# A change to a kernel

A Trainium2 kernel in Tile. Each change is traced through the code before it is run; then its result is given, and at the end why.

## The inputs

From the reference program:

~~~python
D_MODEL = 1024
BATCH = 1
SEQ = 512
DEPTH = 2
DEC_BATCH = 8
DEC_SEQ = 4
PAST_LEN = 4096
PAGE_SIZE = 128
N_MIXERS = 2
N_CONV_LAYERS = (DEPTH + 1) // 2
N_RET_LAYERS = DEPTH // 2
CONV_WIDTH = 3
N_HEADS = 4
QK_DIM = D_MODEL
HEAD_DK = QK_DIM // N_HEADS
V_DIM = 2 * D_MODEL
HEAD_DV = V_DIM // N_HEADS
RET_IN = 2 * QK_DIM + 2 * V_DIM
CHUNK = 128
D_FF = -(-8 * D_MODEL // (3 * 256)) * 256
RMS_EPS = 1e-6
GN_EPS = 1e-6
ROPE_BASE = 10000.0
kernel_name = "hybrid_shortconv_retention_decode_step"
_drawn_inputs = setup_inputs
def setup_inputs(seed: int = 0) -> dict:
    key = jax.random.key(seed)
    ks = jax.random.split(key, 16)
    nrm = jax.random.normal
    D = D_MODEL
    return {
        "x_prompt": nrm(ks[0], (BATCH, SEQ, D), jnp.float32),
        "x_sample": nrm(ks[1], (DEC_BATCH, DEC_SEQ, D), jnp.float32),
        "state_conv": nrm(ks[2], (N_CONV_LAYERS, DEC_BATCH, CONV_WIDTH - 1, D), jnp.float32),
        "state_ret": 0.5 * nrm(ks[3], (N_RET_LAYERS, DEC_BATCH, N_HEADS, HEAD_DK, HEAD_DV), jnp.float32),
        "norm_mix": 1.0 + 0.02 * nrm(ks[4], (DEPTH, D), jnp.float32),
        "norm_ffn": 1.0 + 0.02 * nrm(ks[5], (DEPTH, D), jnp.float32),
        "conv_w_in": nrm(ks[6], (N_CONV_LAYERS, D, 3 * D), jnp.float32) * D ** -0.5,
        "conv_w": nrm(ks[7], (N_CONV_LAYERS, CONV_WIDTH, D), jnp.float32) * CONV_WIDTH ** -0.5,
        "conv_w_out": nrm(ks[8], (N_CONV_LAYERS, D, D), jnp.float32) * D ** -0.5,
        "ret_w_in": nrm(ks[9], (N_RET_LAYERS, D, RET_IN), jnp.float32) * D ** -0.5,
        "ret_gn": 1.0 + 0.02 * nrm(ks[10], (N_RET_LAYERS, V_DIM), jnp.float32),
        "ret_w_out": nrm(ks[11], (N_RET_LAYERS, V_DIM, D), jnp.float32) * V_DIM ** -0.5,
        "ffn_w_gate": nrm(ks[12], (DEPTH, D, D_FF), jnp.float32) * D ** -0.5,
        "ffn_w_up": nrm(ks[13], (DEPTH, D, D_FF), jnp.float32) * D ** -0.5,
        "ffn_w_down": nrm(ks[14], (DEPTH, D_FF, D), jnp.float32) * D_FF ** -0.5,
        "final_norm": 1.0 + 0.02 * nrm(ks[15], (D,), jnp.float32),
    }
def setup_inputs(seed=0):
    import zlib
    import numpy as np
    out = dict(_drawn_inputs(seed))
    spreads = {}
    factors = {'norm_ffn': 3.157, 'ret_gn': 7.439, 'final_norm': 2.848}
    for name, (base, spread) in spreads.items():
        noise = np.random.default_rng([zlib.crc32(name.encode()), seed]).standard_normal(out[name].shape)
        drawn = base * np.exp(spread * noise) if base else spread * noise
        out[name] = __import__('jax').numpy.asarray(drawn.astype(out[name].dtype))
    for name, factor in factors.items():
        out[name] = (out[name] * factor).astype(out[name].dtype)
    return out
~~~

## The kernel

This version passes the check below. Parts that the changes do not touch are left out, as marked.

~~~python
from contextlib import ExitStack
import concourse.bass as bass
import concourse.tile as tile
from concourse import mybir
from concourse._compat import with_exitstack
F32 = mybir.dt.float32
F32R = mybir.dt.float32r
AF = mybir.ActivationFunctionType
ALU = mybir.AluOpType
P = 128
D = 1024
KT = D // P
SEQ = 512
NB = 8
DS = 4
NS = NB * DS
T = SEQ + NS
HT = T // 2
NH = 4
DV = 512
FF = 2816
FJ = FF // P
HJ = FJ // 2
KP = KT // 2
GROUP = 3
PAST = 4096
EPS = 1e-6
NCONST = 512 + 32 + 2 * P + 4 * P + 2
NVEC = 80
LATE = 3
MADE = [0, 4, 3, 7, 1, 5, 2, 6]
def _gamma(h):
    return 1.0 - 2.0 ** (-5.0 - h)
@with_exitstack
def hybrid_decode_kernel(ctx: ExitStack, tc: tile.TileContext, a: dict, o: dict):
    nc = tc.nc
    const = ctx.enter_context(tc.tile_pool(name="const", bufs=1))
    resid = ctx.enter_context(tc.tile_pool(name="resid", bufs=1))
    wts = ctx.enter_context(tc.tile_pool(name="wts", bufs=3))
    uid = [0]
    def nm(s):
        uid[0] += 1
        return f"{s}_{uid[0]}"
    ps = [None]
    def psum():
        return ps[0].tile([P, 2, 512], F32, tag="mm", name=nm("mm"))
    def phase(stack, name, pairs):
        ps[0] = stack.enter_context(tc.tile_pool(name=name, bufs=pairs, space=bass.MemoryType.PSUM))
    cb = const.tile([P, NCONST], F32, tag="cb", name="cb")
# ... lines 50 to 54 left out
    vec = const.tile([P, NVEC], F32, tag="vec", name="vec")
    ones = const.tile([P, P], F32, tag="ones", name="ones")
    nc.vector.memset(ones, 1.0)
    expo = const.tile([P, 8], F32, tag="expo", name="expo")
    nc.vector.memset(expo, -0.5)
    def g_mix(layer, kt):
        return vec[:, layer * KT + kt : layer * KT + kt + 1]
    def g_ffn(layer, kt):
        return vec[:, 16 + layer * KT + kt : 16 + layer * KT + kt + 1]
    def w_cv(j, kt):
        return vec[:, 32 + j * KT + kt : 32 + j * KT + kt + 1]
    def g_ret(i):
        return vec[:, 56 + i : 57 + i]
    def g_fin(kt):
        return vec[:, 72 + kt : 73 + kt]
    x = [resid.tile([P, T], F32, tag=f"x{k}", name=f"x{k}") for k in range(KT)]
    xh = [resid.tile([P, T], F32R, tag=f"xh{k}", name=f"xh{k}") for k in range(KT)]
    xl = [resid.tile([P, T], F32R, tag=f"xl{k}", name=f"xl{k}") for k in range(KT)]
    sqacc = resid.tile([P, T], F32, tag="sqacc", name="sqacc")
    sqlast = resid.tile([P, T], F32, tag="sqlast", name="sqlast")
    R = resid.tile([P, 2, HT], F32, tag="R", name="R")
    rN = resid.tile([P, 6], F32, tag="rN", name="rN")
    last_load = [None]
    def parts2(n, pool=None, tags=("wh", "wl")):
        return [(pool or wts).tile([P, n], F32R, tag=t, name=nm(t)) for t in tags]
    def load_piece(src, n, parts=1):
        w = wts.tile([P, n], F32, tag="w", name=nm("w"))
        wh, wl = parts2(n)
        def load(i):
            c = slice(i * n // parts, (i + 1) * n // parts)
            last_load[0] = nc.sync.dma_start(w[:, c], src[:, c])
            split(wh[:, c], wl[:, c], w[:, c])
        if parts > 1:
            return wh, wl, load
        load(0)
        return wh, wl
    def mm3(out, lh, ll, rh, rl, start, stop):
        nc.tensor.matmul(out, lh, rh, start=start, stop=False)
        nc.tensor.matmul(out, lh, rl, start=False, stop=False)
        nc.tensor.matmul(out, ll, rh, start=False, stop=stop)
    def project(pt, wh, wl, off, ah, al, first=True, last=True, ks=None, hfs=(0, 1)):
        ks = list(ks or range(len(ah)))
        for k in ks:
            c = slice(off + k * P, off + (k + 1) * P)
            for i, (w, act) in enumerate(((wh, ah), (wh, al), (wl, ah))):
                for hf in hfs:
                    nc.tensor.matmul(
                        pt[:, hf, :HT],
                        w[:, c],
                        act[k][:, hf * HT : (hf + 1) * HT],
                        start=(first and k == ks[0] and i == 0),
                        stop=(last and k == ks[-1] and i == 2),
                    )
    def halves(t):
        return t.rearrange("p (a b) -> p a b", a=2)
    def split(dh, dl, src):
        nc.scalar.activation(dh, src, AF.Copy)
        nc.vector.tensor_sub(dl, src, dh.bitcast(F32))
    def split_x(kt, gain):
        nc.scalar.activation(xh[kt], x[kt], AF.Copy, scale=gain)
        nc.vector.scalar_tensor_tensor(
            xl[kt], x[kt], gain, xh[kt].bitcast(F32), op0=ALU.mult, op1=ALU.subtract
        )
    def square_sum(kt, pool, tag="sq", bufs=2, c=slice(0, T), first=0, last=KT - 1):
        if kt == first:
            nc.scalar.activation(sqacc[:, c], x[kt][:, c], AF.Square)
        elif kt == last:
            nc.scalar.activation(sqlast[:, c], x[kt][:, c], AF.Square)
        else:
            sq = pool.tile([P, T], F32, tag=tag, name=nm("sq"), bufs=bufs)
            nc.scalar.activation(sq[:, c], x[kt][:, c], AF.Square)
            nc.gpsimd.tensor_tensor(sqacc[:, c], sqacc[:, c], sq[:, c], op=ALU.add)
    def rsqrt(out, var, n):
        nc.vector.tensor_scalar_add(out, var, EPS)
        nc.gpsimd.tensor_tensor(out, out, expo[: out.shape[0], :n], op=ALU.pow)
    def rms_scale(sample=False):
        pt = psum()
        ms = pt[:, 0, 496:502]
        cols = [slice(tt * P, (tt + 1) * P) for tt in range(4)] + [slice(T - P, T), slice(SEQ, T)]
        for tt in range(6 if sample else 5):
            for w, sq in enumerate((sqacc, sqlast)):
                lhs = sq[:, cols[tt]]
                nc.tensor.matmul(
                    ms[: lhs.shape[1], tt : tt + 1], lhs, mean_w[:, 0:1], start=(w == 0), stop=(w == 1)
                )
        rsqrt(rN[:, :5], ms[:, :5], 5)
        if sample:
            rsqrt(rN[:NS, 5:6], ms[:NS, 5:6], 1)
        diag = sqlast
        for tt in range(4):
            nc.vector.tensor_scalar_mul(diag[:, tt * P : (tt + 1) * P], ident, rN[:, tt : tt + 1])
        nc.vector.tensor_scalar_mul(diag[:, SEQ:], ident[:, P - NS :], rN[:, 4:5])
        for hf in range(2):
            nc.tensor.matmul(
                pt[:, hf, :HT], ones, diag[:, hf * HT : (hf + 1) * HT], start=True, stop=True
            )
        nc.scalar.activation(R, pt[:, :, :HT], AF.Copy)
    last_residual = [None]
    def residual(kt, pt):
        last_residual[0] = nc.vector.tensor_add(halves(x[kt]), halves(x[kt]), pt[:, :, :HT])
    with ExitStack() as c0:
        phase(c0, "ps0", 4)
        tp = c0.enter_context(tc.tile_pool(name="cv", bufs=2))
        one = c0.enter_context(tc.tile_pool(name="cv1", bufs=1))
        fs = one.tile([P, KT, NB, 6], F32, tag="fs", name="fs")
        cs = one.tile([P, KT, 18], F32, tag="cs", name="cs")
        R2 = one.tile([P, 2, HT], F32, tag="R2", name="R2")
        yh = [one.tile([P, T], F32R, tag=f"yh{k}", name=f"yh{k}") for k in range(KT)]
        yl = [one.tile([P, T], F32R, tag=f"yl{k}", name=f"yl{k}") for k in range(KT)]
        st = one.tile([P, KT, NB, 2], F32, tag="st", name="st")
        def start():
            nc.sync.dma_start(vec, a["vec"])
            pieces = [load_piece(a["cvin"][j], KT * P, parts=2) for j in range(3)]
            for kt in range(KT):
                nc.sync.dma_start(x[kt], a["xT"][kt])
# ... lines 170 to 174 left out
            nc.sync.dma_start(st, a["st"])
            nc.gpsimd.tensor_copy(fs[:, :, :, 0:2], st)
            for kt in range(KT):
                square_sum(kt, tp)
            pts = [psum() for _ in range(3)]
            for kt in range(KT):
                for p, pt in zip(pieces, pts):
                    project(pt, p[0], p[1], 0, xh, xl, kt == 0, kt == KT - 1, ks=[kt])
            rms_scale()
            nc.vector.tensor_mul(R2, R, R)
            return pts
        for f in range(KT):
            if f == 0:
                pts = start()
            else:
                pts = []
                for j in range(3):
                    wh, wl = load_piece(a["cvin"][3 * f + j], KT * P)
                    pt = psum()
                    project(pt, wh, wl, 0, xh, xl)
                    pts.append(pt)
            pb, pc, ph = pts
            bR = tp.tile([P, 2, HT], F32, tag="bR", name=nm("bR"))
            nc.vector.tensor_mul(bR, pb[:, :, :HT], R)
            cR = tp.tile([P, 2, HT], F32, tag="cR", name=nm("cR"))
            nc.vector.tensor_mul(cR, pc[:, :, :HT], R2)
            u = tp.tile([P, 2 + T], F32, tag="u", name=nm("u"))
            nc.gpsimd.memset(u[:, 0:2], 0.0)
            nc.vector.tensor_mul(halves(u[:, 2:]), cR, ph[:, :, :HT])
            nc.gpsimd.tensor_copy(
                fs[:, f, :, 2:6], u[:, 2 + SEQ :].rearrange("p (b s) -> p b s", b=NB)
            )
            y = tp.tile([P, T], F32, tag="y", name=nm("y"))
# ... lines 208 to 210 left out
            for j in (1, 2):
                nc.vector.scalar_tensor_tensor(
                    y[:, :SEQ], u[:, j : j + SEQ], w_cv(j, f), y[:, :SEQ], op0=ALU.mult, op1=ALU.add
                )
                nc.vector.scalar_tensor_tensor(
                    ys, fs[:, f, :, j : j + 4], w_cv(j, f), ys, op0=ALU.mult, op1=ALU.add
                )
            nc.gpsimd.tensor_copy(cs[:, f, 0:2], u[:, SEQ : SEQ + 2])
            nc.gpsimd.tensor_copy(
                cs[:, f, 2:18].rearrange("p (b s) -> p b s", b=NB), fs[:, f, :, 4:6]
            )
            by = tp.tile([P, T], F32, tag="by", name=nm("by"))
            nc.vector.tensor_mul(by, y, bR.rearrange("p a b -> p (a b)"))
            split(yh[f], yl[f], by)
        nc.gpsimd.dma_start(o["conv"], cs)
        for n in range(KT):
            wh, wl = load_piece(a["cvout"][n], KT * P)
            pt = psum()
            project(pt, wh, wl, 0, yh, yl)
            residual(n, pt)
            split_x(n, g_ffn(0, n))
            square_sum(n, tp)
    def combine(f):
        nc.gpsimd.tensor_tensor(f[:, 4, :], f[:, 1, :], f[:, 0, :], op=ALU.subtract)
        nc.vector.tensor_sub(f[:, 5, :], f[:, 3, :], f[:, 4, :])
        nc.gpsimd.tensor_tensor(f[:, 1, :], f[:, 3, :], f[:, 1, :], op=ALU.subtract)
        nc.vector.tensor_sub(f[:, 6, :], f[:, 2, :], f[:, 5, :])
    def weights7(src1, src2, sw):
        n = KP * P
        w3, w1 = [wts.tile([P, 2 * n], F32, tag="w", name=nm("w")) for _ in range(2)]
        w2 = sw.tile([P, 2 * n], F32, tag="w2", name=nm("w2"))
        w4 = sw.tile([P, n], F32, tag="w4", name=nm("w4"))
        last_load[0] = nc.sync.dma_start(w3, src2)
        last_load[0] = nc.sync.dma_start(w1, src1)
        a11, a12, a21, a22 = w1[:, :n], w1[:, n:], w3[:, :n], w3[:, n:]
        s2, s1 = w2[:, :n], w2[:, n:]
        nc.gpsimd.tensor_tensor(s1, a21, a22, op=ALU.add)
        nc.vector.tensor_sub(s2, s1, a11)
        nc.gpsimd.tensor_tensor(a21, a11, a21, op=ALU.subtract)
        nc.vector.tensor_sub(w4, a12, s2)
        p1 = parts2(2 * n)
        split(*p1, w1)
        p2 = parts2(2 * n, sw, ("h2", "l2"))
        split(*p2, w2)
        p3 = parts2(2 * n)
        split(*p3, w3)
        p4 = parts2(n, sw, ("h4", "l4"))
        split(*p4, w4)
        def part(p, at):
            return [t[:, at * n : (at + 1) * n] for t in p]
        return {
            1: part(p1, 0), 2: part(p1, 1), 6: part(p2, 0), 5: part(p2, 1),
            7: part(p3, 0), 4: part(p3, 1), 3: part(p4, 0),
        }
    OPERAND = {1: 0, 2: 2, 3: 3, 4: 6, 5: 4, 6: 5, 7: 1}
    class Job:
        def __init__(self, srcs, oh, ol, sw, take):
            self.srcs, self.oh, self.ol, self.sw, self.take = srcs, oh, ol, sw, take
        def prepare(self):
            self.w = weights7(*self.srcs, self.sw)
        def product(self, out, which, first):
            wh, wl = self.w[which]
            at, n = OPERAND[which], len(self.oh)
            for k in range(n):
                c = slice(k * P, (k + 1) * P)
                for i, (w, b) in enumerate(((wh, self.oh), (wh, self.ol), (wl, self.oh))):
                    nc.tensor.matmul(
                        out, w[:, c], b[k][:, at, :],
                        start=(first and k == 0 and i == 0), stop=(k == n - 1 and i == 2),
                        skip_group_check=True,
                    )
        def begin(self):
            pt = psum()
            self.a, self.b = pt[:, 0, :HT], pt[:, 1, :HT]
            self.product(self.a, 1, True)
            self.take("u1", self.a)
        def middle(self):
            self.product(self.a, 6, False)
            self.take("u2", self.a)
            self.c = psum()[:, 0, :HT]
            self.product(self.c, 5, True)
            self.product(self.b, 2, True)
            self.take("c11", self.b)
            self.product(self.a, 7, False)
            self.take("u3", self.a)
            self.take("c22", self.c)
        def end(self):
            self.product(self.a, 4, False)
            self.take("c21", self.a)
            self.product(self.c, 3, False)
            self.take("c12", self.c)
    def run(jobs, after):
        jobs[0].prepare()
        jobs[0].begin()
        for i, job in enumerate(jobs):
            nxt = jobs[i + 1] if i + 1 < len(jobs) else None
            if nxt is not None:
                nxt.prepare()
            job.middle()
            if nxt is not None:
                nxt.begin()
            job.end()
            after(i)
    def summed(dst, finish):
        def take(what, src):
            d = dst()
            at = {"1": d[:, 0, :HT], "2": d[:, 0, HT:], "3": d[:, 1, HT:]}
            if what[0] == "u":
                nc.scalar.activation(at[what[1]], src, AF.Copy)
            elif what != "c21":
                d = at[{"c11": "1", "c12": "2", "c22": "3"}[what]]
                nc.vector.tensor_add(d, d, src)
            finish(what, src)
        return take
    def ffn(layer, next_gain):
        with ExitStack() as c1:
            if layer == 0:
                phase(c1, "ps1", 4)
            else:
                phase(ctx, "ps3", 4)
            tp = c1.enter_context(tc.tile_pool(name=f"ff{layer}", bufs=2))
            sw = c1.enter_context(tc.tile_pool(name=f"sw{layer}", bufs=1))
            one = c1.enter_context(tc.tile_pool(name=f"ffo{layer}", bufs=1))
            oh = [one.tile([P, 7, HT], F32R, tag=f"oh{i}", name=nm("oh")) for i in range(KP)]
            ol = [one.tile([P, 7, HT], F32R, tag=f"ol{i}", name=nm("ol")) for i in range(KP)]
            def hidden(m):
                s = m % KP
                return (xh[s], xh[s + KP]), (xl[s], xl[s + KP])
            def tail(m, g, u):
                hs, ls = hidden(m)
                for i in range(2):
                    split(hs[i], ls[i], u[:, i, :])
            def first_pair():
                pts, ks = [], list(range(KT))
                for q in range(2):
                    ws = [load_piece(a["ffgu"][layer, 2 * j + q], KT * P) for j in (0, HJ)]
                    pts += [psum() for _ in ws]
                    for part in (ks[:KP], ks[KP:]) if q == 0 else (ks,):
                        for (wh, wl), pt in zip(ws, pts[-2:]):
                            project(pt, wh, wl, 0, xh, xl, part[0] == ks[0], part[-1] == ks[-1], ks=part)
                    if q == 0:
                        rms_scale()
                g = tp.tile([P, 2, T], F32, tag="g", name=nm("g"))
                u = tp.tile([P, 2, T], F32, tag="u", name=nm("u"))
                for i in range(2):
                    nc.vector.tensor_mul(halves(g[:, i, :]), pts[i][:, :, :HT], R)
                    nc.scalar.activation(g[:, i, :], g[:, i, :], AF.Silu)
                for i in range(2):
                    nc.vector.tensor_mul(halves(u[:, i, :]), pts[2 + i][:, :, :HT], R)
                    nc.gpsimd.tensor_tensor(u[:, i, :], u[:, i, :], g[:, i, :], op=ALU.mult)
                tail(0, g, u)
            def gate_up(m):
                made = {}
                def tile2(tag):
                    if tag not in made:
                        made[tag] = tp.tile([P, 2, T], F32, tag=tag, name=nm(tag))
                    return made[tag]
                def gate(what, src):
                    g = tile2("g")
                    if what == "c21":
                        nc.scalar.activation(g[:, 1, :HT], src, AF.Silu)
                    elif what == "c22":
                        nc.scalar.activation(g[:, 1, HT:], g[:, 1, HT:], AF.Silu)
                    elif what == "c12":
                        nc.scalar.activation(g[:, 0, :], g[:, 0, :], AF.Silu)
                def up(what, src):
                    g, u = tile2("g"), tile2("u")
                    if what == "c21":
                        nc.vector.tensor_mul(u[:, 1, :HT], src, g[:, 1, :HT])
                    elif what == "c22":
                        nc.gpsimd.tensor_tensor(u[:, 1, HT:], u[:, 1, HT:], g[:, 1, HT:], op=ALU.mult)
                    elif what == "c12":
                        nc.gpsimd.tensor_tensor(u[:, 0, :], u[:, 0, :], g[:, 0, :], op=ALU.mult)
                        tail(m, g, u)
                return [
                    Job(
                        [a["ffgu"][layer, 2 * j + q] for j in (m, m + HJ)], oh, ol, sw,
                        summed(lambda tag="gu"[q]: tile2(tag), (gate, up)[q]),
                    )
                    for q in range(2)
                ]
            def group_acts(ms):
                hl = [hidden(m) for m in ms]
                return [h[i] for i in range(2) for h, _ in hl], [l[i] for i in range(2) for _, l in hl]
            def group_weights(n, ms):
                c = slice(ms[0] * P, (ms[-1] + 1) * P)
                w = wts.tile([P, 2, len(ms) * P], F32, tag="w", name=nm("w"))
                for i in range(2):
                    last_load[0] = nc.sync.dma_start(w[:, i, :], a["ffdn"][layer, i * KT + n][:, c])
                wh, wl = parts2(2 * len(ms) * P)
                split(wh, wl, w.rearrange("p a b -> p (a b)"))
                return wh, wl
            def down(ms, order):
                ah, al = group_acts(ms)
                held = {m % KP for m in ms}
                for n in order:
                    wh, wl = group_weights(n, ms)
                    pt = psum()
                    project(pt, wh, wl, 0, ah, al)
                    residual(n, pt)
                    if ms[-1] == HJ - 1:
                        if next_gain is not None and n % KP not in held:
                            split_x(n, next_gain(n))
                        square_sum(n, tp, "g", 2, first=order[0], last=made_in[-1])
                if next_gain is not None and ms[-1] == HJ - 1:
                    for n in order:
                        if n % KP in held:
                            split_x(n, next_gain(n))
            made_in = MADE if layer == 0 else list(range(KT))
            first_pair()
            groups = [list(range(m, min(m + GROUP, HJ))) for m in range(0, HJ, GROUP)]
            jobs = [job for m in range(1, HJ) for job in gate_up(m)]
            def after(i):
                m = i // 2 + 1
                if i % 2 and m % GROUP == 0:
                    down(groups[m // GROUP - 1], range(KT))
            for k in range(KP):
                f = one.tile([P, 7, HT], F32, tag="f", name=nm("f"))
                for i in range(2):
                    nc.vector.scalar_tensor_tensor(
                        f[:, 2 * i : 2 * i + 2, :], halves(x[k + i * KP]), g_ffn(layer, k + i * KP), R,
                        op0=ALU.mult, op1=ALU.mult,
                    )
                combine(f)
                split(oh[k], ol[k], f)
            run(jobs, after)
            last = groups[-1]
            late = LATE if layer == 1 else 0
            down(last, made_in[: KT - late])
            if layer == 1:
                final(last, group_acts(last), group_weights, one, tp)
    def final(ms, acts, group_weights, one, tp):
        ah, al = acts
        ws = [group_weights(n, ms) for n in range(KT - LATE, KT)]
        y6 = one.tile([P, 7, HT], F32, tag="f", name="y6")
        y2 = tp.tile([P, 2, HT], F32, tag="u", name="y2")
        for hf in range(2):
            c = slice(hf * HT, (hf + 1) * HT)
            for n in range(KT - LATE, KT):
                wh, wl = ws[n - KT + LATE]
                pt = psum()
                project(pt, wh, wl, 0, ah, al, hfs=(hf,))
                nc.vector.tensor_add(x[n][:, c], x[n][:, c], pt[:, hf, :HT])
                square_sum(n, tp, "g", 2, c=c)
        for hf in range(2):
            c = slice(hf * HT, (hf + 1) * HT)
            pt = psum()
            mq = pt[:, 0, 496:499]
            for i, at in enumerate((0, P, HT - P)):
                for w, sq in enumerate((sqacc, sqlast)):
                    cols = slice(hf * HT + at, hf * HT + at + P)
                    nc.tensor.matmul(
                        mq[:, i : i + 1], sq[:, cols], mean_w[:, 0:1], start=(w == 0), stop=(w == 1)
                    )
            rsqrt(rN[:, :3], mq, 3)
            diag = sqacc[:, c]
            for i in range(2):
                nc.vector.tensor_scalar_mul(diag[:, i * P : (i + 1) * P], ident, rN[:, i : i + 1])
            nc.vector.tensor_scalar_mul(diag[:, 2 * P :], ident[:, 3 * P - HT :], rN[:, 2:3])
            nc.tensor.matmul(pt[:, 0, :HT], ones, diag, start=True, stop=True)
            nc.scalar.activation(R[:, hf, :], pt[:, 0, :HT], AF.Copy)
            y = [y6[:, kt, :] if kt < 6 else y2[:, kt - 6, :] for kt in range(KT)]
            for kt in range(KT):
                if kt in (1, 3):
                    nc.scalar.activation(y[kt], x[kt][:, c], AF.Copy, scale=g_fin(kt))
                    nc.gpsimd.tensor_tensor(y[kt], y[kt], R[:, hf, :], op=ALU.mult)
                else:
                    nc.vector.scalar_tensor_tensor(
                        y[kt], x[kt][:, c], g_fin(kt), pt[:, 0, :HT], op0=ALU.mult, op1=ALU.mult
                    )
            for i in range(4):
                q = nc.sync if i % 2 else nc.scalar
                q.dma_start(o["yT"][hf][:, 2 * i : 2 * i + 2], y6[:, 2 * i : 2 * i + 2, :] if i < 3 else y2)
    ffn(0, lambda kt: g_mix(1, kt))
    with ExitStack() as c2:
        phase(c2, "ps2", 2)
        p1 = c2.enter_context(tc.tile_pool(name="ps2s", bufs=4, space=bass.MemoryType.PSUM))
        def bank():
            return p1.tile([P, 512], F32, tag="sm", name=nm("sm"))
        tp = c2.enter_context(tc.tile_pool(name="rt", bufs=2))
        one = c2.enter_context(tc.tile_pool(name="rt1", bufs=1))
        sp = c2.enter_context(tc.tile_pool(name="st", bufs=8))
        cos = one.tile([P, T], F32, tag="cos", name="cos")
        sin = one.tile([P, T], F32, tag="sin", name="sin")
# ... lines 495 to 497 left out
        qm = one.tile([P, 2, 4, 2, 8], F32, tag="qm", name="qm")
        scp = one.tile([P, P], F32R, tag="scp", name="scp")
        nc.gpsimd.memset(scp.bitcast(F32), 0.0)
        nc.gpsimd.memset(qm, 0.0)
        places = one.tile([NS, 4, P], F32R, tag="places", name="places")
        with tc.issue_after(last_residual[0].ins):
            nc.vector.tensor_copy(places, cb[:NS, 800 : 800 + 4 * P].rearrange("p (w c) -> p w c", w=4))
        def grouped(t):
            return t.rearrange("p (g c) -> p g c", g=4)
        def placed(out, hi, lo, w):
            nc.tensor.matmul(out, places[:, 2 * w, :], hi, start=True, stop=False)
            nc.tensor.matmul(out, places[:, 2 * w + 1, :], lo, start=False, stop=True)
        rms_scale(True)
        def token_tiles(tt):
            return slice(tt * P, (tt + 1) * P)
        def qk_start(h):
            st = {}
            gt = tp.tile([P, 2, T], F32, tag="gt", name=nm("gt"), bufs=1)
            nc.sync.dma_start(gt, a["gtab"][h])
            nc.vector.tensor_mul(halves(gt[:, 0, :]), halves(gt[:, 0, :]), R)
            nc.vector.tensor_mul(halves(gt[:, 1, :]), halves(gt[:, 1, :]), R)
            st["gt"] = gt
            st["rot"] = [
                tp.tile([P, 2, T], F32, tag=f"rot{w}", name=nm("rot"), bufs=1) for w in range(2)
            ]
            return st
        def qk_project(h, st, which, dt):
            wh, wl = load_piece(a["rtqk"][h, which * 2 + dt], KT * P)
            pt = psum()
            project(pt, wh, wl, 0, xh, xl, ks=MADE if h == 0 else None)
            r = st["rot"][which]
            nc.vector.tensor_mul(halves(r[:, dt, :]), pt[:, :, :HT], halves(st["gt"][:, which, :]))
            if dt == 0:
                return
            t0 = tp.tile([P, T], F32, tag="rt0", name=nm("rt0"), bufs=1)
            t1 = tp.tile([P, T], F32, tag="rt1", name=nm("rt1"), bufs=1)
            nc.vector.tensor_mul(t1, r[:, 0, :], sin)
            nc.vector.tensor_mul(r[:, 0, :], r[:, 0, :], cos)
            nc.gpsimd.tensor_tensor(t0, r[:, 1, :], sin, op=ALU.mult)
            nc.gpsimd.tensor_tensor(r[:, 1, :], r[:, 1, :], cos, op=ALU.mult)
            nc.vector.tensor_sub(r[:, 0, :], r[:, 0, :], t0)
            nc.vector.tensor_add(r[:, 1, :], r[:, 1, :], t1)
        def qk_split(h, st, which):
            r = st["rot"][which]
            th = tp.tile([P, 2, SEQ], F32R, tag=f"qkh{which}", name=nm("qkh"), bufs=1)
            tl = tp.tile([P, 2, SEQ], F32R, tag=f"qkl{which}", name=nm("qkl"), bufs=1)
            split(th, tl, r[:, :, :SEQ])
            st["qk"[which]] = (th, tl)
        def value(h, st):
            pv = [bank() for _ in range(4)]
            pvs = psum()
            for c in range(4):
                wh, wl = load_piece(a["rtv"][h, c], 2 * DV)
                for k2 in range(2):
                    kt = 2 * c + k2
                    cw = slice(k2 * DV, (k2 + 1) * DV)
                    for tt in range(5):
                        ts_ = token_tiles(tt) if tt < 4 else slice(SEQ, T)
                        out = pv[tt] if tt < 4 else pvs[:NS, 0, :]
                        nc.tensor.matmul(out, xh[kt][:, ts_], wh[:, cw], start=(kt == 0), stop=False)
                        nc.tensor.matmul(out, xh[kt][:, ts_], wl[:, cw], start=False, stop=False)
                        nc.tensor.matmul(out, xl[kt][:, ts_], wh[:, cw], start=False, stop=(kt == KT - 1))
                if c == 1:
                    qk_split(h, st, 1)
# ... lines 562 to 570 left out
            v2 = tp.tile([NS, 2, DV], F32R, tag="v2", name=nm("v2"), bufs=1)
            nc.scalar.activation(v2[:, 0, :], pvs[:NS, 0, :], AF.Copy, scale=rN[:NS, 5:6])
            nc.vector.scalar_tensor_tensor(
                v2[:, 1, :], pvs[:NS, 0, :], rN[:NS, 5:6], v2[:, 0, :].bitcast(F32),
                op0=ALU.mult, op1=ALU.subtract,
            )
            vh = tp.tile([P, 4, DV], F32R, tag="vyh", name=nm("vh"), bufs=1)
            vl = tp.tile([P, 4, DV], F32R, tag="vyl", name=nm("vl"), bufs=1)
            for tt in range(4):
                nc.scalar.activation(vh[:, tt, :], pv[tt], AF.Copy, scale=rN[:, tt : tt + 1])
                nc.vector.scalar_tensor_tensor(
                    vl[:, tt, :], pv[tt], rN[:, tt : tt + 1], vh[:, tt, :].bitcast(F32),
                    op0=ALU.mult, op1=ALU.subtract,
                )
            st["v"] = (vh, vl, v2)
        def keys(h, st):
# ... lines 587 to 595 left out
            knh = tp.tile([P, 2, 512], F32R, tag=th, name=nm("knh"), bufs=1)
            knl = tp.tile([P, 2, 512], F32R, tag=tl, name=nm("knl"), bufs=1)
# ... lines 598 to 601 left out
            k2 = tp.tile([NS, 2, 2 * P], F32R, tag="k2", name=nm("k2"), bufs=1)
            split(k2[:, 0, :], k2[:, 1, :], pt[:NS, 0, : 2 * P])
            st["kn"] = (knh, knl, k2)
        def state(h, st):
# ... lines 606 to 615 left out
            for dt in range(2):
                so = sp.tile([P, DV], F32, tag="S", name=nm("so"))
                nc.scalar.activation(so, pt[:, dt, :], AF.Copy)
                nc.sync.dma_start(o["retp"][h, dt], so)
        def sample_operands(h, st):
            k2, v2 = st["kn"][2], st["v"][2]
            pt = psum()
            placed(pt[:, 0, :], v2[:, 0, :], v2[:, 1, :], 0)
            placed(pt[:, 1, : 2 * P], k2[:, 0, :], k2[:, 1, :], 1)
            vs = tp.tile([P, DV], F32R, tag="vs", name=nm("vs"), bufs=1)
            nc.scalar.activation(vs, pt[:, 0, :], AF.Copy)
            kns = tp.tile([P, 2, 2 * P], F32R, tag="kns", name=nm("kns"), bufs=1)
            for r in range(2):
                nc.vector.tensor_scalar_mul(kns[:, r, :], pt[:, 1, : 2 * P], mask_r[:, r : r + 1])
            st["vs"], st["kns"] = vs, kns
        def gate_project(h, st, n):
            if n == 0:
                st["gate"] = tp.tile([P, 4, T], F32, tag="gate", name=nm("gate"), bufs=1)
            wh, wl = load_piece(a["rtg"][h, n], KT * P)
            pt = psum()
            project(pt, wh, wl, 0, xh, xl)
            g = halves(st["gate"][:, n, :])
            nc.vector.tensor_mul(g, pt[:, :, :HT], R)
            nc.scalar.activation(g, g, AF.Silu)
            nc.gpsimd.tensor_scalar_mul(g, g, g_ret(h * 4 + n))
        def scores(h, st, jt):
            if jt == 0:
                st["sh"] = tp.tile([P, 1280], F32R, tag="skh", name=nm("sh"), bufs=1)
                st["sl"] = tp.tile([P, 1280], F32R, tag="skl", name=nm("sl"), bufs=1)
# ... lines 645 to 656 left out
            sf = tp.tile([P, n], F32, tag="sf", name=nm("sf"), bufs=1)
            nc.vector.tensor_mul(sf, pt[:, :n], mask_p[:, :n])
            split(st["sh"][:, at : at + n], st["sl"][:, at : at + n], sf)
        def normalized(src):
            bst = tp.tile([P, 6], F32, tag="bst", name=nm("bst"))
            mv = tp.tile([P, 2], F32, tag="mv", name=nm("mv"))
            rs = tp.tile([P, 1], F32, tag="rs", name=nm("rs"))
            nc.vector.bn_stats(bst, src)
            nc.vector.bn_aggr(mv, bst)
            rsqrt(rs, mv[:, 1:2], 1)
            yn = tp.tile([P, DV], F32, tag="yn", name=nm("yn"), bufs=2)
            nc.vector.tensor_scalar(yn, src, mv[:, 0:1], rs, op0=ALU.subtract, op1=ALU.mult)
            return yn
        def inner(h, st, it):
            vh, vl, _ = st["v"]
            pt = bank()
            for jt in range(it + 1):
                at = jt * SEQ - P * (jt * (jt - 1) // 2) + (it - jt) * P
                c = slice(at, at + P)
                mm3(pt, st["sh"][:, c], st["sl"][:, c], vh[:, jt, :], vl[:, jt, :], jt == 0, jt == it)
            return normalized(pt)
        def gated(h, st, yn, it):
            pt = bank()
            for n in range(4):
                nc.tensor.transpose(pt[:, token_tiles(n)], yn[:, token_tiles(n)], ident)
            if it < 4:
                gs = st["gate"][:, :, token_tiles(it)]
                nc.vector.tensor_mul(gs, gs, pt.rearrange("p (n t) -> p n t", n=4))
            else:
                gs = st["gate"][:, :, SEQ:].rearrange("p n (g c) -> p n g c", g=4)
                ys = pt.rearrange("p (n g c) -> p n g c", n=4, g=4)[:, :, :, 0:8]
                nc.vector.tensor_mul(gs, gs, ys)
        def sample_scores(h, st):
# ... lines 690 to 695 left out
            ss = tp.tile([NS, NS], F32, tag="ss", name=nm("ss"), bufs=1)
            nc.vector.tensor_mul(ss, pt[:NS, 0, :NS], mask_s[:NS])
            s2 = tp.tile([NS, 2, NS], F32R, tag="s2", name=nm("s2"), bufs=1)
# ... lines 699 to 701 left out
        def sample_states(h, st, r, dt):
# ... lines 703 to 707 left out
            for g in range(4):
                s = sp.tile([P, DV], F32, tag="S", name=nm("S"))
# ... lines 710 to 724 left out
        def out_project(h, st):
            yhh = tp.tile([P, 4, T], F32R, tag="vyh", name=nm("yh"), bufs=1)
            yll = tp.tile([P, 4, T], F32R, tag="vyl", name=nm("yl"), bufs=1)
# ... lines 728 to 774 left out
        for kt in range(KT):
# ... lines 776 to 778 left out
def _tables(np):
    half = P
    inv = np.power(np.float32(10000.0), -np.arange(half, dtype=np.float32) / np.float32(half)).astype(np.float32)
    pos = np.concatenate([np.arange(SEQ), np.tile(PAST + np.arange(DS), NB)]).astype(np.float32)
    ang = (inv[:, None] * pos[None, :]).astype(np.float32).astype(np.float64)
    rope = np.stack([np.cos(ang), np.sin(ang)]).astype(np.float32)
    tp, ts = np.arange(SEQ), np.tile(np.arange(DS), NB)
# ... lines 786 to 800 left out
    for w, at in enumerate(((0, 2), (1,), (0, 1), (2,))):
# ... lines 802 to 805 left out
def kernel(**inputs):
# ... lines 807 to 812 left out
    def pieces(m, kt):
        k, n = m.shape
        return m.reshape(kt, P, n // P, P).transpose(2, 1, 0, 3).reshape(n // P, P, kt * P)
    def tiles(v):
        return v.reshape(-1, P).T
# ... lines 818 to 820 left out
    gu = np.stack(
        [
            np.stack([pieces(w["ffn_w_gate"][l], KT), pieces(w["ffn_w_up"][l], KT)], axis=1).reshape(2 * FJ, P, D)
            for l in range(2)
        ]
    )
# ... lines 827 to 860 left out
    for name, v in ins.items():
        v = np.ascontiguousarray(v)
        arrays[f"in_{name}_dram"] = v
        a[name] = nc.dram_tensor(f"in_{name}_dram", v.shape, f32, kind="ExternalInput").ap()
    for name, shape in outs.items():
        o[name] = nc.dram_tensor(f"out_{name}_dram", shape, f32, kind="ExternalOutput").ap()
# ... lines 867 to 883 left out
~~~

## The check

Each version is built for the chip and then run in the instruction-level simulator with its race detector on. The run must end, and the outputs must be finite and agree with the reference within bounds. A version can fail by a data race, a semaphore race, a deadlock, NaN or inf, wrong values, a read of memory that it has not written, or a refusal by the build. The simulator fills memory that was never written with NaN and refuses most reads of bytes that still belong to an earlier tile. Tile gives a tile its slot at its first write; tiles of one tag take their slots in the order in which the code first writes them, while other ready work may be reordered; a deadlock over slots is found when the kernel is built.

## Change 1, to the kernel above

~~~diff
--- before.py
+++ after.py
@@ -23,6 +23,7 @@
 HJ = FJ // 2
 KP = KT // 2
 GROUP = 3
+WHOLE = 2
 PAST = 4096
 EPS = 1e-6
 NCONST = 512 + 32 + 2 * P + 4 * P + 2
@@ -77,9 +78,13 @@
     last_load = [None]
     def parts2(n, pool=None, tags=("wh", "wl")):
         return [(pool or wts).tile([P, n], F32R, tag=t, name=nm(t)) for t in tags]
-    def load_piece(src, n, parts=1):
-        w = wts.tile([P, n], F32, tag="w", name=nm("w"))
-        wh, wl = parts2(n)
+    def load_piece(src, n, parts=1, sw=None):
+        if sw is None:
+            w = wts.tile([P, n], F32, tag="w", name=nm("w"))
+            wh, wl = parts2(n)
+        else:
+            w = sw.tile([P, n], F32, tag="w2", name=nm("w2"))
+            wh, wl = parts2(n, sw, ("h2", "l2"))
         def load(i):
             c = slice(i * n // parts, (i + 1) * n // parts)
             last_load[0] = nc.sync.dma_start(w[:, c], src[:, c])
@@ -230,11 +235,13 @@
             residual(n, pt)
             split_x(n, g_ffn(0, n))
             square_sum(n, tp)
-    def combine(f):
-        nc.gpsimd.tensor_tensor(f[:, 4, :], f[:, 1, :], f[:, 0, :], op=ALU.subtract)
-        nc.vector.tensor_sub(f[:, 5, :], f[:, 3, :], f[:, 4, :])
-        nc.gpsimd.tensor_tensor(f[:, 1, :], f[:, 3, :], f[:, 1, :], op=ALU.subtract)
-        nc.vector.tensor_sub(f[:, 6, :], f[:, 2, :], f[:, 5, :])
+    def operands(f, oh, ol):
+        nc.vector.tensor_sub(f[:, 4, :], f[:, 1, :], f[:, 0, :])
+        nc.vector.tensor_sub(f[:, 1, :], f[:, 3, :], f[:, 1, :])
+        split(oh[:, 0:5, :], ol[:, 0:5, :], f)
+        nc.vector.tensor_sub(f[:, 0, :], f[:, 3, :], f[:, 4, :])
+        nc.vector.tensor_sub(f[:, 1, :], f[:, 2, :], f[:, 0, :])
+        split(oh[:, 5:7, :], ol[:, 5:7, :], f[:, 0:2, :])
     def weights7(src1, src2, sw):
         n = KP * P
         w3, w1 = [wts.tile([P, 2 * n], F32, tag="w", name=nm("w")) for _ in range(2)]
@@ -328,7 +335,8 @@
                 phase(c1, "ps1", 4)
             else:
                 phase(ctx, "ps3", 4)
-            tp = c1.enter_context(tc.tile_pool(name=f"ff{layer}", bufs=2))
+            tp = c1.enter_context(tc.tile_pool(name=f"ff{layer}", bufs=3))
+            fp = c1.enter_context(tc.tile_pool(name=f"ffp{layer}", bufs=2))
             sw = c1.enter_context(tc.tile_pool(name=f"sw{layer}", bufs=1))
             one = c1.enter_context(tc.tile_pool(name=f"ffo{layer}", bufs=1))
             oh = [one.tile([P, 7, HT], F32R, tag=f"oh{i}", name=nm("oh")) for i in range(KP)]
@@ -340,30 +348,48 @@
                 hs, ls = hidden(m)
                 for i in range(2):
                     split(hs[i], ls[i], u[:, i, :])
-            def first_pair():
-                pts, ks = [], list(range(KT))
-                for q in range(2):
-                    ws = [load_piece(a["ffgu"][layer, 2 * j + q], KT * P) for j in (0, HJ)]
-                    pts += [psum() for _ in ws]
-                    for part in (ks[:KP], ks[KP:]) if q == 0 else (ks,):
-                        for (wh, wl), pt in zip(ws, pts[-2:]):
-                            project(pt, wh, wl, 0, xh, xl, part[0] == ks[0], part[-1] == ks[-1], ks=part)
-                    if q == 0:
-                        rms_scale()
-                g = tp.tile([P, 2, T], F32, tag="g", name=nm("g"))
-                u = tp.tile([P, 2, T], F32, tag="u", name=nm("u"))
+            def operand(k):
+                f = fp.tile([P, 5, HT], F32, tag="f", name=nm("f"))
                 for i in range(2):
-                    nc.vector.tensor_mul(halves(g[:, i, :]), pts[i][:, :, :HT], R)
-                    nc.scalar.activation(g[:, i, :], g[:, i, :], AF.Silu)
-                for i in range(2):
-                    nc.vector.tensor_mul(halves(u[:, i, :]), pts[2 + i][:, :, :HT], R)
-                    nc.gpsimd.tensor_tensor(u[:, i, :], u[:, i, :], g[:, i, :], op=ALU.mult)
-                tail(0, g, u)
+                    nc.vector.scalar_tensor_tensor(
+                        f[:, 2 * i : 2 * i + 2, :], halves(x[k + i * KP]), g_ffn(layer, k + i * KP), R,
+                        op0=ALU.mult, op1=ALU.mult,
+                    )
+                operands(f, oh[k], ol[k])
+            def whole_pairs():
+                ks, us = list(range(KT)), []
+                for m in range(WHOLE):
+                    gu, pts = [], []
+                    ws = [
+                        load_piece(a["ffgu"][layer, 2 * j + q], KT * P, sw=sw if q and j >= HJ else None)
+                        for q in range(2) for j in (m, m + HJ)
+                    ]
+                    for q in range(2):
+                        pts.append([psum() for _ in range(2)])
+                        for part in (ks[:KP], ks[KP:]) if m + q == 0 else (ks,):
+                            for (wh, wl), pt in zip(ws[2 * q :], pts[q]):
+                                project(pt, wh, wl, 0, xh, xl, part[0] == ks[0], part[-1] == ks[-1], ks=part)
+                        if m + q == 0:
+                            rms_scale()
+                    for q in range(2):
+                        d = tp.tile([P, 2, T], F32, tag="gu", name=nm("gu"))
+                        gu.append(d)
+                        for i in range(2):
+                            nc.vector.tensor_mul(halves(d[:, i, :]), pts[q][i][:, :, :HT], R)
+                            if q == 0:
+                                nc.scalar.activation(d[:, i, :], d[:, i, :], AF.Silu)
+                            else:
+                                nc.gpsimd.tensor_tensor(d[:, i, :], d[:, i, :], gu[0][:, i, :], op=ALU.mult)
+                    us.append(gu[1])
+                    for k in range(2 * m, KP if m == WHOLE - 1 else 2 * m + 2):
+                        operand(k)
+                for m in range(WHOLE):
+                    tail(m, None, us[m])
             def gate_up(m):
                 made = {}
                 def tile2(tag):
                     if tag not in made:
-                        made[tag] = tp.tile([P, 2, T], F32, tag=tag, name=nm(tag))
+                        made[tag] = tp.tile([P, 2, T], F32, tag="gu", name=nm(tag))
                     return made[tag]
                 def gate(what, src):
                     g = tile2("g")
@@ -411,39 +437,30 @@
                     if ms[-1] == HJ - 1:
                         if next_gain is not None and n % KP not in held:
                             split_x(n, next_gain(n))
-                        square_sum(n, tp, "g", 2, first=order[0], last=made_in[-1])
+                        square_sum(n, tp, "gu", 3, first=order[0], last=made_in[-1])
                 if next_gain is not None and ms[-1] == HJ - 1:
                     for n in order:
                         if n % KP in held:
                             split_x(n, next_gain(n))
             made_in = MADE if layer == 0 else list(range(KT))
-            first_pair()
+            whole_pairs()
             groups = [list(range(m, min(m + GROUP, HJ))) for m in range(0, HJ, GROUP)]
-            jobs = [job for m in range(1, HJ) for job in gate_up(m)]
+            jobs = [job for m in range(WHOLE, HJ) for job in gate_up(m)]
             def after(i):
-                m = i // 2 + 1
+                m = i // 2 + WHOLE
                 if i % 2 and m % GROUP == 0:
                     down(groups[m // GROUP - 1], range(KT))
-            for k in range(KP):
-                f = one.tile([P, 7, HT], F32, tag="f", name=nm("f"))
-                for i in range(2):
-                    nc.vector.scalar_tensor_tensor(
-                        f[:, 2 * i : 2 * i + 2, :], halves(x[k + i * KP]), g_ffn(layer, k + i * KP), R,
-                        op0=ALU.mult, op1=ALU.mult,
-                    )
-                combine(f)
-                split(oh[k], ol[k], f)
             run(jobs, after)
             last = groups[-1]
             late = LATE if layer == 1 else 0
             down(last, made_in[: KT - late])
             if layer == 1:
-                final(last, group_acts(last), group_weights, one, tp)
-    def final(ms, acts, group_weights, one, tp):
+                final(last, group_acts(last), group_weights, fp, tp)
+    def final(ms, acts, group_weights, fp, tp):
         ah, al = acts
         ws = [group_weights(n, ms) for n in range(KT - LATE, KT)]
-        y6 = one.tile([P, 7, HT], F32, tag="f", name="y6")
-        y2 = tp.tile([P, 2, HT], F32, tag="u", name="y2")
+        ya = fp.tile([P, 4, HT], F32, tag="f", name="ya")
+        yb = tp.tile([P, 4, HT], F32, tag="gu", name="yb")
         for hf in range(2):
             c = slice(hf * HT, (hf + 1) * HT)
             for n in range(KT - LATE, KT):
@@ -451,7 +468,7 @@
                 pt = psum()
                 project(pt, wh, wl, 0, ah, al, hfs=(hf,))
                 nc.vector.tensor_add(x[n][:, c], x[n][:, c], pt[:, hf, :HT])
-                square_sum(n, tp, "g", 2, c=c)
+                square_sum(n, tp, "gu", 3, c=c)
         for hf in range(2):
             c = slice(hf * HT, (hf + 1) * HT)
             pt = psum()
@@ -469,7 +486,7 @@
             nc.vector.tensor_scalar_mul(diag[:, 2 * P :], ident[:, 3 * P - HT :], rN[:, 2:3])
             nc.tensor.matmul(pt[:, 0, :HT], ones, diag, start=True, stop=True)
             nc.scalar.activation(R[:, hf, :], pt[:, 0, :HT], AF.Copy)
-            y = [y6[:, kt, :] if kt < 6 else y2[:, kt - 6, :] for kt in range(KT)]
+            y = [(ya, yb)[kt // 4][:, kt % 4, :] for kt in range(KT)]
             for kt in range(KT):
                 if kt in (1, 3):
                     nc.scalar.activation(y[kt], x[kt][:, c], AF.Copy, scale=g_fin(kt))
@@ -480,7 +497,7 @@
                     )
             for i in range(4):
                 q = nc.sync if i % 2 else nc.scalar
-                q.dma_start(o["yT"][hf][:, 2 * i : 2 * i + 2], y6[:, 2 * i : 2 * i + 2, :] if i < 3 else y2)
+                q.dma_start(o["yT"][hf][:, 2 * i : 2 * i + 2], (ya, yb)[i // 2][:, i % 2 * 2 : i % 2 * 2 + 2, :])
     ffn(0, lambda kt: g_mix(1, kt))
     with ExitStack() as c2:
         phase(c2, "ps2", 2)
~~~

### Trace

1. Hunks in diff order.
 - Constant `WHOLE = 2`.
 - `load_piece` gains `sw`; with it the tile tags are `w2`, `h2`, `l2` of the one-buffer pool `sw`.
 - `combine` becomes `operands(f, oh, ol)`, its subtracts all on VectorE, with two splits and a 5-row `f`.
 - Pool `ff` goes to bufs=3 and a new pool `ffp` has bufs=2.
 - `first_pair` becomes `operand` plus `whole_pairs`, for m = 0 and 1.
 - Tags `g` and `u` merge into `gu`.
 - `square_sum` uses tag `gu` with 3 buffers.
 - Jobs start at m = 2, and `after` uses `i // 2 + WHOLE`.
 - `final` takes `fp`; `y6`/`y2` become `ya`/`yb`, four rows each.

2. Does the `sw` branch of `load_piece` fit its tags? `weights7` makes `w2` as `[P, 2 * n]` with n = KP*P = 512, so 1024 fp32, and `h2`/`l2` have the same size. The new call has n = KT*P = 1024. The sizes agree. The writer is the DMA into `w`, then `split` writes both parts, before `project` reads them.

3. Do four weight pieces per m fit three `wts` buffers? `ws` runs (q0,m), (q0,m+11), (q1,m), (q1,m+11). `sw=sw if q and j >= HJ` holds only for the last, so three come from `wts` and one from `sw`. For m = 1, the first three wait for the m = 0 projections of `ws[0..2]`, and the `sw` piece waits for m = 0, q = 1. Those matmuls come earlier in the code and need nothing from m = 1. Job 0's `weights7` then reuses `w2` after m = 1's split has read it. No cycle.

4. Is the weight pairing right? `zip(ws[2 * q :], pts[q])` ends after two pairs: q = 0 takes pieces 0 and 1, q = 1 takes 2 and 3. `2 * j + q` selects gate for q = 0 and up for q = 1, as the packing by `np.stack([gate, up], axis=1)` shows. Correct.

5. PSUM: four tiles of two banks. At m = 0: two for q = 0, one in `rms_scale`, two for q = 1, five in all. The fifth takes a slot while the q = 0 pair is still unread. Can it? The `rms_scale` tile is last read by `nc.scalar.activation(R, ...)`, which needs only earlier matmuls and scales, so it frees itself. At m = 1 the four tiles wait for the `tensor_mul` reads of m = 0, written earlier. At q = 0 of m = 0, `part` is 0..3 then 4..7; start falls at k = 0 and stop at k = 7, each once per half. It closes.

6. Tag `gu` in `whole_pairs`: first writes are g0, u0, g1, u1, on three slots. g0, u0 and g1 fill them; u0 stays live until the late `tail(0, None, us[0])`. Does u1 block? It needs g0's slot, and g0's last reader is the GpSimd multiply into u0. That multiply waits on the silu of g0 and the VectorE write of u0, both before m = 1. u1 gets the slot. Then both tails release u0 and u1, and u1's multiply releases g1.

7. Tag `gu` in the jobs. `run` issues up_m.middle, gate_{m+1}.begin, up_m.end, so the first writes are g2, u2, g3, u3, and so on.
 - g_{m+1} is the third live tile, beside g_m and u_m. Its slot was u_{m-1}'s, released by `tail(m-1)` in the earlier up end.
 - u_{m+1} is written at up_{m+1}.begin, after up_m.end and any `down`. It takes g_m's slot, last read by the c12 multiply of up_m.
 - For m = 2 the predecessors are those of step 6. For m = 10, the last, no next gate follows; `square_sum` tiles then rotate through freed slots.
 Every wait points backwards.

8. Group arithmetic. Jobs number 2*(11-2) = 18. At i = 3, m = 3 and group [0,1,2] goes down; at i = 9, m = 6; at i = 15, m = 9, group [6,7,8]. At i = 17, m = 10 triggers nothing, and `down(last)` handles [9,10]. Does hidden data get overwritten early? At i = 3 only gate 4 has begun; `tail(4)`, which reuses s = 0, comes with job 5. Correct.

9. Late tails: `tail(0)` and `tail(1)` write xh/xl 0, 4, 1 and 5. The readers of the normalized input, `project` for m = 0 and 1, all precede them in the code, so Tile records the write-after-read dependency. `operand` reads `x`, not `xh`. Nothing later needs the old contents, because the jobs read `oh`/`ol`.

10. `operands`: f0..f3 are written by two `scalar_tensor_tensor`. f4 = f1-f0 comes first, then f1 = f3-f1. The first split fills indices 0..4 with f0, f3-f1, f2, f3, f1-f0. Then f0 = f3-f4 and f1 = f2-f0 go to indices 5 and 6. The old block gave f5 = f3-f4 and f6 = f2-f5, the same values under the same `OPERAND` indices. Is row 0 overwritten before the split reads it? Both reads of the first split precede in code and overlap the rewritten rows, so the tracked dependency holds. Every operand is in SBUF. The Trainium skill's VectorE page warns that same-engine read-after-write needs a semaphore; Tile generates these, so chained subtracts are ordered.

11. Is each `oh[k]` made? m = 0 gives k = 0, 1; m = 1 gives `range(2, 4)`. All four precede job 0. Pool `ffp` has two slots for four `f` tiles; f of k = 2 follows the last split of k = 0. R is written by `rms_scale` at m = 0, before any `operand`.

12. Space per partition: before, g and u were 2*4352 each and f was 7616, 25024 bytes in all. Now 3*4352 + 2*5440 = 23936. It shrinks.

13. `final`: `ya` [P,4,272] is 4352 bytes within the 5440 slot of `f`; `yb` is 4352, equal to a `gu` slot. kt 0..3 index `ya`, 4..7 index `yb` at kt-4. Stores: i = 0 takes ya 0:2, i = 1 ya 2:4, i = 2 yb 0:2, i = 3 yb 2:4, matching `2 * i`. `yb` is first written after the square tiles of n = 5 and 6 in both halves, so no square tile waits on it. The second half rewrites rows that the first half's DMAs read, and those reads are tracked.

14. Left-out lines cover mostly retention and host packing. The riskiest new access is u1's write into the third-plus-one `gu` tile while u0 is held. It is closed by the multiply `d[:, i, :], d[:, i, :], gu[0][:, i, :]` for m = 0, which ends g0's life beforehand. The forecast is a pass.

Verdict before the run: it passes the check (chance of passing: 90 in 100).

### Result

The version passed the check.

## Why change 1 passed

A near version deadlocked:

~~~text
DeadlockException: Deadlock detected!
Tile wh_236_2769 (needed by I-2771, InstActivation from kernel.py::116) is waiting for a slot of tag 'wh' of pool 'wts' (bufs=3); all of that tag's slots are held by wh_212_2479, wh_215_2485, wh_221_2610.
Tile w_247_2801 (needed by I-2805, InstDMACopy from kernel.py::253) is waiting for a slot of tag 'w' of pool 'wts' (bufs=3); all of that tag's slots are held by w_232_2759, w_233_2760, w_246_2800.
Tile mm_206_2425 (needed by I-2426, InstMatmult from kernel.py::142) is waiting for a slot of tag 'mm' of pool 'ps1' (bufs=4); all of that tag's slots are held by mm_196_2217, mm_197_2218, mm_204_2327, mm_205_2328.
[cut]
~~~

From that version to this one:

~~~diff
--- before.py
+++ after.py
@@ -133,5 +133,5 @@
         nc.vector.tensor_scalar_add(out, var, EPS)
         nc.gpsimd.tensor_tensor(out, out, expo[: out.shape[0], :n], op=ALU.pow)
-    def rms_scale(sample=False, behind=None):
+    def rms_scale(sample=False):
         pt = psum()
         ms = pt[:, 0, 496:502]
@@ -150,6 +150,4 @@
             nc.vector.tensor_scalar_mul(diag[:, tt * P : (tt + 1) * P], ident, rN[:, tt : tt + 1])
         nc.vector.tensor_scalar_mul(diag[:, SEQ:], ident[:, P - NS :], rN[:, 4:5])
-        if behind is not None:
-            behind()
         for hf in range(2):
             nc.tensor.matmul(
@@ -363,14 +361,14 @@
                 for m in range(WHOLE):
                     gu, pts = [], []
+                    ws = [
+                        load_piece(a["ffgu"][layer, 2 * j + q], KT * P, sw=sw if q and j >= HJ else None)
+                        for q in range(2) for j in (m, m + HJ)
+                    ]
                     for q in range(2):
-                        ws = [
-                            load_piece(a["ffgu"][layer, 2 * j + q], KT * P, sw=sw if q and j >= HJ else None)
-                            for j in (m, m + HJ)
-                        ]
-                        pts.append([psum() for _ in ws])
+                        pts.append([psum() for _ in range(2)])
                         for part in (ks[:KP], ks[KP:]) if m + q == 0 else (ks,):
-                            for (wh, wl), pt in zip(ws, pts[q]):
+                            for (wh, wl), pt in zip(ws[2 * q :], pts[q]):
                                 project(pt, wh, wl, 0, xh, xl, part[0] == ks[0], part[-1] == ks[-1], ks=part)
-                        if m + q == 1:
+                        if m + q == 0:
                             rms_scale()
                     for q in range(2):
~~~

The easiest place to break was the PSUM pool: tag `mm` has 4 slots, and at m = 0 the code makes 2 + 1 + 2 = 5 tiles. The q = 0 pair is read only by `nc.vector.tensor_mul(halves(d[:, i, :]), pts[q][i][:, :, :HT], R)`, which needs the `R` that `rms_scale` writes. `if m + q == 0:` runs `rms_scale` while only two slots are held. Its tile is the third, ends with the copy into `R`, and its end waits on neither pair. The q = 1 pair then fits.

The near version had `if m + q == 1:`. That first holds at m = 0, q = 1, when both pairs are held. The message shows it: `mm_206_2425`, needed by `InstMatmult` I-2426, waits while `mm_196_2217`, `mm_197_2218`, `mm_204_2327` and `mm_205_2328` fill the pool. Six names lie between 197 and 204, matching two pieces of three tiles each; 206 is the next name and line 142 counts to the matmul in `rms_scale`. The four tiles need `R`, and `R` needs the fifth. The `wh` and `w` waits are likely consequences. The deciding rule, a slot is freed only after its tile's last use (here a read), fits the message and the code.

On a chip. No chip run of this version is shown, and a pass in the simulator leaves that open.

The trace in hindsight. Step 5 decided it: it counted five tiles on four slots and showed that the `rms_scale` tile "frees itself". Step 14 named the fourth `gu` tile as riskiest; that access is sound, but the near run puts the closest danger in step 5's PSUM slots. The counts of steps 3, 6, 7 and 8 hold, and 25024 and 23936 bytes in step 12 recount. The result settles the slot doubts of steps 3, 5, 6 and 7 and, for the check only, the late tails and `operands` order. No step rested on left-out lines.

To carry over. When a change moves or delays the producer of a factor that every PSUM evacuation needs, count the pool's tiles already held at that point, and check that the producer's own tile still has a slot.
